# A change to a kernel

A Trainium2 kernel in raw Bass. Each change is traced through the code before it is run; then its result is given, and at the end why.

## The inputs

From the reference program:

~~~python
D_MODEL = 1024
BATCH = 1
SEQ = 512
DEPTH = 1
DEC_BATCH = 8
DEC_SEQ = 8
PAST_LEN = 1024
PAGE_SIZE = 128
HEAD_DIM = 64
MIX_WIDTH = D_MODEL
GROUP_WIDTH = MIX_WIDTH // 4
N_GROUP_HEADS = GROUP_WIDTH // HEAD_DIM
H_RWKV = N_GROUP_HEADS
H_FOX = N_GROUP_HEADS
H_MOBA = N_GROUP_HEADS
H_SB = N_GROUP_HEADS
H_ATT = H_FOX + H_MOBA + H_SB
RWKV_DECAY_RANK = 64
RWKV_A_RANK = 64
RWKV_GATE_RANK = 128
N_RWKV_COLS = 3 * GROUP_WIDTH + RWKV_DECAY_RANK + RWKV_A_RANK + RWKV_GATE_RANK
N_IN = N_RWKV_COLS + 3 * H_ATT * HEAD_DIM + H_FOX
D_FF = 4 * D_MODEL
MOBA_BLOCK = 256
MOBA_TOPK = 3
Q_BLOCK = 128
MOBA_Q_BLOCK = 64
RMS_EPS = 1e-6
RWKV_GN_EPS = 64e-5
RWKV_DECAY_OFFSET = 0.5
FORGET_BIAS = 3.0
POOL_NUM = 5
POOL_DEN = 4
kernel_name = 'hybrid_rwkv7_fox_moba_stickbreaking_step'
~~~

The reference program's inputs, by name, type and shape:

~~~text
x_prompt: float32 [1, 512, 1024]
x_sample: float32 [8, 8, 1024]
cache_kv: float32 [1, 80, 128, 2, 12, 64]
cache_logf: float32 [1, 80, 128, 4]
state_wkv: float32 [1, 8, 4, 64, 64]
state_shift: float32 [1, 8, 1024]
page_table: int32 [8, 8]
attn_norm: float32 [1, 1024]
w_in: float32 [1, 1024, 3332]
rwkv_mu: float32 [1, 1024]
rwkv_w0: float32 [1, 256]
rwkv_w_up: float32 [1, 64, 256]
rwkv_a0: float32 [1, 256]
rwkv_a_up: float32 [1, 64, 256]
rwkv_g_up: float32 [1, 128, 256]
rwkv_k_k: float32 [1, 256]
rwkv_k_a: float32 [1, 256]
rwkv_r_k: float32 [1, 4, 64]
rwkv_gn_w: float32 [1, 256]
rwkv_gn_b: float32 [1, 256]
q_norm: float32 [1, 8, 64]
k_norm: float32 [1, 8, 64]
b_forget: float32 [1, 4]
w_out: float32 [1, 1024, 1024]
mlp_norm: float32 [1, 1024]
w_mlp_up: float32 [1, 1024, 4096]
w_mlp_down: float32 [1, 4096, 1024]
~~~

## The kernel

This version passes the check below. Parts that the changes do not touch are left out, as marked.

~~~python
from contextlib import ExitStack
import numpy as np
import concourse.bass as bass
from concourse import mybir
F32 = mybir.dt.float32
I32 = mybir.dt.int32
F32R = mybir.dt.float32r
ALU = mybir.AluOpType
ACT = mybir.ActivationFunctionType
AX = mybir.AxisListType
D = 1024
SEQ, DB, DT = 512, 8, 8
NS = DB * DT
T = SEQ + NS
PAST, PAGE = 1024, 128
NPG = PAST // PAGE
# ... lines 17 to 22 left out
CH = 64
NCH = T // CH
# ... lines 25 to 31 left out
KEYS = PAST + NS
# ... lines 33 to 38 left out
K_ID, K_ONE, K_CAU, K_STR, K_ID64 = 0, 128, 256, 384, 512
K_IOTA = 576
N_CST = 580
R_SU, R_IU, R_LEV, R_L1, R_L1T, R_BM = 0, 576, 1152, 1472, 1536, 1600
N_RC = 2112
S_MASK, S_HB, S_IOTA, S_QBD = 0, 256, 512, 516
N_SC = S_QBD
NG_B = 4
A_FROM = 23
N_W = 3 * 4096 + 64
N_PC = 64
def constants():
    p = np.arange(128)
    cst = np.zeros((128, N_CST), np.float32)
# ... lines 53 to 59 left out
    rc = np.zeros((128, N_RC), np.float32)
    same = q[:, None] // DT == t[None, :] // DT
    for at, keep in ((R_SU, q[:, None] < t[None, :]), (R_IU, q[:, None] <= t[None, :])):
# ... lines 63 to 75 left out
    for g in range(2):
        for strict in range(2):
            seen = (t[None, :] % DT < r[:, None]) if strict else (t[None, :] % DT <= r[:, None])
            ok = (t[None, :] // DT == 4 * g + owner[:, None]) & seen
            c0 = S_MASK + (2 * g + strict) * 64
            sc[:, c0:c0 + 64] = np.where(ok, 0, NEG)
        for row in range(32):
# ... lines 83 to 88 left out
def build(nc, d, o):
    ctx = ExitStack()
    with ctx:
        def sb(name, shape, dt=F32):
            return ctx.enter_context(nc.sbuf_tensor(name, shape, dt))
        def sem(name):
            return ctx.enter_context(nc.semaphore(name))
        cst = sb("cst", [128, N_CST])
# ... lines 97 to 99 left out
        rc = sb("rc", [128, N_RC])
# ... lines 101 to 108 left out
        with ExitStack() as before:
            W, HM, QK, AR = (before.enter_context(nc.sbuf_tensor(n, shape, F32)) for n, shape in (
# ... lines 111 to 117 left out
        WH = sb("WH", [128, 2, 2048], F32R)
# ... lines 119 to 129 left out
        PS = ctx.enter_context(nc.psum_tensor("PS", [128, 8 * 512], F32))
# ... lines 131 to 139 left out
        def slot(n):
            if n >= 17:
                return Wf[:, 4096 + (n - 17) * 2 * T:4096 + (n - 16) * 2 * T].rearrange("p (a t) -> p a t", a=2)
            return AR[:, n, :].rearrange("p (a t) -> p a t", a=2)
        def chunked(n):
            return slot(n).rearrange("p a (c s) -> p a c s", s=CH)
# ... lines 146 to 188 left out
        S0 = X4[:, 0:1024].rearrange("p (a b i) -> p a b i", a=2, b=DB)
        hexp = X4[:, 1024:2048].rearrange("p (a b i) -> p a b i", a=2, b=DB)
        uexp = AR[:, 7, 0:1024].rearrange("p (a b i) -> p a b i", a=2, b=DB)
# ... lines 192 to 222 left out
        Z = [[ARf[:, at2 + x * KEYS:at2 + (x + 1) * KEYS] for x in range(3)], [Zw[:, 0, :], Zw[:, 1, :], X4[:, 0:KEYS]]]
        T1 = ARf[:, at1:at1 + KEYS]
# ... lines 225 to 239 left out
        G = [usf[:, 1664:2176], rc[:, 1600:2112]]
# ... lines 241 to 244 left out
        def u_form(e, low):
# ... lines 246 to 248 left out
            else:
                at = 8 * SEQ + s * 2048 + 1024 * low
                ap = U[:, at:at + 1024]
# ... lines 252 to 267 left out
        v_step = sem("v_step")
# ... lines 269 to 290 left out
        lact = sem("lact")
        lora_ps = sem("lora_ps")
        lora_ev = sem("lora_ev")
        kksq_ready = sem("kksq_ready")
        hs_ps = sem("hs_ps")
        hs_ev = sem("hs_ev")
        kkstd_ready = sem("kkstd_ready")
        bonus_in = sem("bonus_in")
        exp_in = sem("exp_in")
# ... lines 300 to 305 stand in the diff
        masked_ready = sem("masked_ready")
        logf_in = sem("logf_in")
        logf_a = sem("logf_a")
        logf_ready = sem("logf_ready")
        gnstd_ready = sem("gnstd_ready")
        rw_done = sem("rw_done")
        s1_ready = sem("s1_ready")
        lt_ps = sem("lt_ps")
# ... lines 314 to 318 left out
        sums_out = nc.dram_tensor("sums_out", [4, SEQ], F32, kind="Internal").ap()
# ... lines 320 to 394 left out
        QC = 384
        QH = QC // 2
        QW = [QC] * 5 + [QC + 4]
        P_COLS = [(N_RW, QC), (0, QC), (QC, QC), (2 * QC, N_RW - 2 * QC)]
# ... lines 399 to 409 left out
        def part(whole, i, low):
            cols = P_COLS[i][1]
            at = (i % 2) * (N_W // 2 + 32) + (0 if low else 8 * cols)
# ... lines 413 to 456 left out
        FIRST_UP = [(14336, 16384), (4608, 6656)]
        def mlp_place(ring, q):
# ... lines 459 to 461 left out
            at = FIRST_UP[q][int(ring is WH)]
# ... lines 463 to 511 left out
        def orows(name, i, c0, c1):
            t0, nr = TILES[i]
            if i < 4:
                return o[name + "_prompt"][t0:t0 + nr, c0:c1]
            return o[name + "_sample"][:, c0:c1]
        def pair(n, width=2 * 288):
            return PS[:, n * 1024:(n + 1) * 1024].rearrange("p (a t) -> p a t", a=2)[:, :, 0:width // 2]
        def page_at(eng, n):
            return bass.ds(eng.value_load(pt_sb[0:1, n:n + 1], min_val=0, max_val=d["cache_kv"].shape[1] - 1), 1)
        def halves(ap):
            return ap.rearrange("p (a t) -> p a t", a=2)
        STEPS = [(k, a) for k in ("LT", "L", "ArbT", "LkT", "ArkT", "Vt", "KQt", "BEt", "KEt") for a in (0, 1)]
        for lev in range(5):
            STEPS += [(f"{k}{lev}", a) for k in (("W", "dX", "dXT") if lev < 4 else ("W", "dXT")) for a in (0, 1)]
        STEPS += [(k, a) for k in ("T1", "HT", "H", "G", "MT", "N") for a in (0, 1)]
# ... lines 527 to 532 stand in the diff
        def by_act(n):
            return sum(kind in BY_ACT for kind, a in STEPS[:n])
        def evacuated(eng, n):
            if n - by_act(n):
                eng.wait_ge(c_ev, n - by_act(n))
            if by_act(n):
                eng.wait_ge(x_ev, by_act(n))
        UNITS = [(qt, j) for qt in range(3) for j in range(H_ATT // 2)] + [(3, j) for j in (0, 4, 1, 5, 2, 3)]
        NU = len(UNITS)
# ... lines 542 to 548 left out
        NB_G = DB // NG_B
# ... lines 550 to 569 left out
        ACT_ITEMS = items("""
# ... lines 571 to 580 left out
            F0 Zx4 Zx5 T0 At23 Mh0 Mh1 Wo1 Mh2 Mh3 Mh4 Mh5 Mh6 F1 Mh7 T1
# ... lines 582 to 604 left out
        def page_wait(eng, kind, s):
            at = page_slot(kind, s)
            same = [x for x in PAGES[:PAGES.index((kind, s)) + 1] if page_slot(*x) == at]
            eng.wait_ge(in_page[at], 64 * len(same))
        def load_pages(eng, kind, s):
            at = page_slot(kind, s)
# ... lines 611 to 623 left out
            for bb in range(NG_B):
                src = d["cache_kv"][0, homes[bb], :, int(kind == "V"), :, :]
                eng.dma_start(ring4[at][:, bb, :], src.rearrange("n t h c -> (n t) (h c)")).then_inc(in_page[at], 64 // NG_B)
# ... lines 627 to 637 left out
        def _(sp):
            for i, (t0, nr) in enumerate(TILES):
                sp.dma_start(xin[0:nr, i, :], xrows(i)).then_inc(in_x[i], 16)
                if i == 0:
                    sp.dma_start(cst[:, :], d["cst"]).then_inc(in_cst, 16)
                    sp.dma_start(prm[:, :], d["prm"]).then_inc(in_prm, 16)
                elif i == 1:
                    c0, cols = P_COLS[0]
                    for n, k in enumerate(P_PARTS):
                        sp.dma_start(piece_raw(0)[:, k, :], w_in[:, k, c0:c0 + cols]).then_inc(in_wp[n], 16)
            def load_piece(i):
                if i >= 2:
                    sp.wait_ge(*piece_used(i - 2))
                c0, cols = P_COLS[i]
                sp.dma_start(piece_raw(i), w_in[:, :, c0:c0 + cols]).then_inc(in_w[i % 2], 16)
# ... lines 653 to 666 left out
            sp.dma_start(rc[:, 0:RC_KEPT], d["rc"][:, 0:RC_KEPT]).then_inc(in_rc, 16)
# ... lines 668 to 672 left out
            sp.dma_start(knorm, d["k_norm"].rearrange("l h d -> l (h d)").to_broadcast([128, 512])).then_inc(in_kn, 16)
# ... lines 674 to 676 left out
            sp.dma_start(rc[:, RC_KEPT:], d["rc"][:, RC_KEPT:]).then_inc(in_rc, 16)
# ... lines 678 to 682 left out
            for h in range(4):
                sp.dma_start(cb[:, h, :], sums_out[h:h + 1, :].to_broadcast([128, SEQ])).then_inc(in_cb, 16)
            sp.wait_ge(in_const, 16 * 2)
            load_forgets(sp, 0, in_lf)
            sp.wait_ge(c_ps, AT["U", 1] + 1)
            load_pages(sp, "K", 0)
            sp.wait_ge(masked_ready, 2)
            sp.dma_start(rc[:, 0:N_SC], d["sc"]).then_inc(in_sc, 16)
            sp.wait_ge(c_ps, AT["Y", 1] + 1)
# ... lines 692 to 729 left out
        def _(pool):
            ADD = ALU.add
# ... lines 732 to 756 left out
            for g in (2, 3):
                pool.wait_ge(qk_normed, 5 * (g + 1))
                for i, (t0, nr) in enumerate(TILES):
                    c0 = (g - 2) * QC
# ... lines 761 to 785 left out
        def _(pe):
            mm, turn = nc.tensor.matmul, nc.tensor.transpose
            pe.wait_ge(in_cst, 16)
            def turn_row(i):
# ... lines 790 to 793 left out
                base = 2048 + (i % 2) * 1024
# ... lines 795 to 876 left out
            def turn_qk(g, tiles):
                for t in tiles:
# ... lines 879 to 887 left out
                    base = turned_bank(r) * 512
# ... lines 889 to 901 left out
            def lora_products(a):
# ... lines 903 to 908 left out
                for hf in range(2):
                    cols = slice(hf * 288, (hf + 1) * 288)
                    if a == 2:
                        for j in range(2):
                            last = mm(pair(2 + j)[:, hf, :], lora[:, 256 + j * 128:256 + (j + 1) * 128], xm[:, 7, cols],
                                      start=True, stop=True)
                        continue
                    for i, rows in enumerate((slice(0, 64), slice(64, 128))):
                        last = mm(pair(2 + i)[:, hf, :], lora[rows, a * 128:(a + 1) * 128], xm[rows, 6, cols],
# ... lines 918 to 928 left out
            for m in range(8):
                last = turn(PS[0:9, 2048 + m * 128:2048 + (m + 1) * 128], pT[:, m, SEQ - 1:T:DT], ident)
            last.then_inc(shift_ps, 1)
            tile(1, 1)
            for a, x in enumerate(((1, 2), (2, 4), (1, 3))):
# ... lines 934 to 953 left out
                turn_qk(g - 1, [4])
                tile(g, 3)
            for t in range(4):
                tile(5, t)
            pe.wait_ge(ops_ready, 1)
            pe.wait_ge(qkv_ev, 30)
            def begin(kind, a, *after):
                n = AT[kind, a]
# ... lines 962 to 1011 stand in the diff
                for c in range(1, 8):
# ... lines 1013 to 1019 stand in the diff
                    mm(PS[:, 512:768], ident, cst[:, 0:256], start=True, stop=True)
                    yield
                pe.wait_ge(masked_ready, 2)
                pe.wait_ge(in_s0, 16)
# ... lines 1024 to 1059 stand in the diff
                        out = pair(AT[kind, a] % 2)
                        for hf in range(2):
                            last = mm(out[:, hf, :], ones_head, slot(src)[:, a, hf * 288:(hf + 1) * 288], start=True, stop=True)
                        last.then_inc(c_ps, 1)
                        yield
            def log_sums(n):
                if n == 1:
                    pe.wait_ge(tr_ev, 20)
                    pe.wait_ge(logf_ready, 1)
# ... lines 1069 to 1071 left out
                    mm(PS[0:32, 2560:2560 + NS], lfx, ident[0:NS, 0:NS], start=True, stop=True).then_inc(lt_ps, 1)
            def scores(u):
# ... lines 1074 to 1082 left out
                for h in range(2):
                    rows = slice(64 * h, 64 * h + 64)
                    last = mm(PS[:, (4 + h) * 512:(4 + h) * 512 + nk], qT[rows, j, qt * 128:(qt + 1) * 128],
                              kT[rows, j, 0:nk], start=True, stop=True)
# ... lines 1087 to 1164 left out
            def times_values(g, j):
# ... lines 1166 to 1176 left out
                for x in range(3):
                    for bb in range(NG_B):
                        rows = slice(32 * bb, 32 * bb + 32)
                        cols = [(x * 256, 256)] if j < NPG or x != 1 else [(256, 128), (384, 128)]
# ... lines 1181 to 1330 left out
            def quad(i):
                r, j = i // 4 + 1, i % 4
                X, Z, Y, B = (quad_bank(i, n) for n in range(4))
                def product(n, moving, bank, start):
                    wH, wL = form(WH, n, r), form(WL, n, r)
                    for k in range(4):
                        last = mm3(PS[:, bank * 512:bank * 512 + 288], (wH[:, k, :], wL[:, k, :]),
                                   (moving[0][:, k, :], moving[1][:, k, :]), start and k == 0, k == 3, skip=not start)
                    last.then_inc(g_ps, 1)
                def plain(jj, a):
# ... lines 1341 to 1438 left out
        def _(act):
            steps = [0]
            def link(ins):
                steps[0] += 1
                ins.then_inc(a_step, 1)
                act.wait_ge(a_step, steps[0])
# ... lines 1445 to 1463 left out
            def first_high(n):
                act.wait_ge(in_wp[n], 16)
                f(piece_hi(0)[:, P_PARTS[n], :], piece_raw(0)[:, P_PARTS[n], :], ACT.Copy).then_inc(g_hi, 1)
            def second_high(n):
                piece_wait(act, 1)
                c = slice(n * 128, (n + 1) * 128)
                f(piece_hi(1)[:, :, c], piece_raw(1)[:, :, c], ACT.Copy).then_inc(g_hi, 1)
            def take_mixed(m):
                act.wait_ge(p_ps, m + 1)
                f(halves(pT[:, m, :]), pair((m + 1) % 3 + 1), ACT.Copy).then_inc(p_ready, 1)
            def take(g, t):
# ... lines 1475 to 1482 left out
                dst = ring[0:nr, g % 2, t, :]
                if g == 5:
                    rows, at = (slice(0, nr), QC) if t < 4 else (slice(64, 64 + NS), QC - QH)
                    f(logf[0:nr, 4 * t:4 * t + 4], PS[rows, bank + at:bank + at + 4], ACT.Copy)
                if t < 4:
                    f(dst, PS[0:nr, bank:bank + QC], ACT.Copy).then_inc(qkv_ev, 1)
                else:
                    f(dst[:, 0:QH], PS[0:nr, bank:bank + QH], ACT.Copy)
                    f(dst[:, QH:QC], PS[64:64 + NS, bank:bank + QC - QH], ACT.Copy).then_inc(qkv_ev, 1)
# ... lines 1492 to 1499 left out
            def deviations(g):
                act.wait_ge(sq_used, max(R_AT[g, t] for t in range(5)) + 1)
                c = g % 2
                f(qrs[:, c:c + 5], qss[:, c:c + 5], ACT.Sqrt, scale=1.0 / HD, bias=eps).then_inc(qstd_ready, 1)
            def take_lora(j):
                act.wait_ge(lora_ps, j // 2 + 1)
                if j < 4:
                    c = (C_W0, C_A0)[j % 2] + j // 2
                    dst = halves(slot((8, 9)[j % 2])[:, j // 2, :])
                    f(dst, pair(2 + j % 2), ACT.Sigmoid, bias=prm[:, c:c + 1]).then_inc(lora_ev, 1)
                else:
                    dst = halves(slot(10)[:, j % 2, :])
                    f(dst, pair(2 + j % 2), ACT.Copy).then_inc(lora_ev, 1)
# ... lines 1513 to 1565 left out
            f(slot(12), slot(12), ACT.Exp, scale=-0.5).then_inc(kkstd_ready, 1)
            act.wait_ge(exp_in, 1)
            for dst, src, sign in ((1, 1, 1.0), (2, 0, 1.0), (3, 0, -1.0), (7, 7, 1.0)):
                f(slot(dst), slot(src), ACT.Exp, scale=sign).then_inc(exp_out, 1)
# ... lines 1570 to 1588 left out
            def take_p(u):
# ... lines 1590 to 1592 left out
                for h in range(2):
                    act.wait_ge(pt_ps, 2 * u + h + 1)
                    bank = turned_at(u) + h
                    f(PTp[:, h, 0:nk], PS[:, bank * 512:bank * 512 + nk], ACT.Copy).then_inc(pt_ev, 1)
# ... lines 1597 to 1615 left out
                act.wait_ge(a_in, u + 1)
                link(f(t1, t1, ACT.Exp))
                f(t1, t1, ACT.Ln, bias=1.0).then_inc(a_mid, 1)
            def take_product(n):
                kind, a = STEPS[n]
                if kind in BY_ACT:
                    dst, scale = BY_ACT[kind]
                    act.wait_ge(c_ps, n + 1)
                    if kind == "GV":
# ... lines 1625 to 1631 stand in the diff
                    act.wait_ge(kt_used, m - 3)
                f(KTr[m % 4], PS[:, KEY_BANK[m] * 512:(KEY_BANK[m] + 1) * 512], ACT.Copy).then_inc(kt_ev, 1)
            def softplus_exp(g):
                act.wait_ge(z_low, g + 1)
                f(T1, T1, ACT.Exp).then_inc(a_step, 1)
                steps[0] += 1
            def softplus_log(g):
                act.wait_ge(a_step, steps[0])
                f(T1, T1, ACT.Ln, bias=1.0).then_inc(z_ln, 1)
# ... lines 1641 to 1656 left out
            def take_result(g):
                act.wait_ge(spv_ps, NJ * (g + 1))
                act.wait_ge(zr_ready, g + 1)
                for x in range(3):
                    src = PS[:, 6 * 512 + x * 256:6 * 512 + (x + 1) * 256]
                    scale = zinv[:, 2 * g + x:2 * g + x + 1] if x < 2 else 1.0
                    f(Ys[:, x * 256:(x + 1) * 256], src, ACT.Copy, scale=scale).then_inc(ys_ready, 1)
            def place_result(g):
                act.wait_ge(yt_ps, g + 1)
                c0 = SEQ + g * NG_B * DT
                src = PS[:, 6 * 512:6 * 512 + 6 * 128].rearrange("p (x k b h q) -> p x k b h q", x=3, k=2, b=NG_B, h=4)
                for k in range(2):
                    for hf in range(2):
                        rows = slice(64 * hf, 64 * hf + 64)
                        dst = mixT[rows, 2 + k:8:2, c0:c0 + NG_B * DT].rearrange("p x (b q) -> p x b q", b=NG_B)
                        f(dst, src[rows, :, k, :, 2 * k + hf, :], ACT.Copy).then_inc(yt_ev, 1)
            def split_out(i):
                act.wait_ge(in_wo[i], 16)
                f(out_hi[i], out_raw[i], ACT.Copy).then_inc(o_hi, 1)
            def split_mix(n):
# ... lines 1677 to 1684 left out
                f(h2H[:, j, 0:SEQ], mixT[:, j, 0:SEQ], ACT.Copy).then_inc(mix_hi, 1)
            for what, i in ACT_ITEMS:
# ... lines 1687 to 1699 left out
                elif what == "G":
                    evacuated(act, len(STEPS))
                    f(slot(14), slot(14), ACT.Exp, scale=-0.5).then_inc(gnstd_ready, 1)
# ... lines 1703 to 1717 left out
            def split_hi(q):
# ... lines 1719 to 1722 left out
                f(mlp_place(WH, q), mlp_place(Wraw, q), ACT.Copy).then_inc(w_hi, 1)
            def half_hi(r, d, h):
# ... lines 1725 to 1727 left out
                f(piece_half(WH, r, d, h), piece_half(Wraw, r, d, h), ACT.Copy).then_inc(w_hi, 1)
            def mix_form_hi(r, d):
# ... lines 1730 to 1736 left out
                f(u_form(e, False), raw_quarter(*MIX_RAW[d]), ACT.Copy).then_inc(m_hi, 1)
            split_out(2)
            split_out(3)
            def square_rows(p):
# ... lines 1741 to 1745 left out
                f(rstd[:, i:i + 1], ssq[:, i:i + 1], ACT.Sqrt, scale=1.0 / D, bias=eps).then_inc(std_ready, 1)
            def split_h2(p):
                t0, nr = TILES[OUT_TILES[p]]
                act.wait_ge(h2_f, p + 1)
                f(h2H[:, :, t0:t0 + nr], h2f[:, p % 2, :, 0:nr], ACT.Copy).then_inc(h_hi, 1)
# ... lines 1751 to 1761 left out
            def square_u(m, row, r):
                f(us_raw[:, m % 2, :], r[:, SEQ:T], ACT.Square)
                f(HL[:, row, 0:NS], r[:, SEQ:T], ACT.Square)
                f(u_raw_rows[:, row, :], r[:, 0:SEQ], ACT.Square).then_inc(u_raw, 1)
# ... lines 1766 to 1778 left out
            def copy_p1(i):
# ... lines 1780 to 1782 left out
                f(P1c, PS[:, quad_bank(i, 0) * 512:quad_bank(i, 0) * 512 + 288], ACT.Copy).then_inc(x_copied, 1)
# ... lines 1784 to 1869 left out
        def _(dve):
            steps = [0]
            def link(ins):
                steps[0] += 1
                ins.then_inc(v_step, 1)
                dve.wait_ge(v_step, steps[0])
# ... lines 1876 to 1878 left out
            MUL, ADD, SUB, MAX, MIN = ALU.mult, ALU.add, ALU.subtract, ALU.max, ALU.min
# ... lines 1880 to 1892 left out
            def take_turned(i):
                t0, nr = TILES[i]
                base = 2048 + (i % 2) * 1024
# ... lines 1896 to 1986 left out
            ts(omka, prm[:, C_KA:C_KA + 2], -1.0, 1.0, MUL, ADD).then_inc(v_step, 1)
            steps[0] += 1
            link(ts(gq, prm[:, C_QN:C_QN + 6], HD ** -0.5, None, MUL))
            def mix(m):
# ... lines 1991 to 1993 left out
                tt(x[:, 1:SEQ], p[:, 0:SEQ - 1], p[:, 1:SEQ], SUB).then_inc(v_step, 1)
                ts(x[:, 0:1], p[:, 0:1], -1.0, None, MUL).then_inc(v_step, 1)
                tt(xs4[:, :, 1:DT], ps4[:, :, 0:DT - 1], ps4[:, :, 1:DT], SUB).then_inc(v_step, 1)
                tt(xs4[:, :, 0:1], shift0[:, m, :].unsqueeze(2), ps4[:, :, 0:1], SUB).then_inc(v_step, 1)
                steps[0] += 4
                dve.wait_ge(v_step, steps[0])
# ... lines 2000 to 2002 left out
                else:
                    ins.then_inc(v_step, 1)
# ... lines 2005 to 2021 left out
            dve.wait_ge(v_step, steps[0])
# ... lines 2023 to 2086 left out
            link(copy(pc[:, :, 0:8], slot(2)[:, :, CH - 1:SEQ:CH]))
            link(copy(pc[:, :, 8:16], slot(2)[:, :, SEQ + DT - 1:T:DT]))
# ... lines 2089 to 2097 left out
            def log_sums(n):
                if n == 0:
                    dve.wait_ge(qkv_ev, 30)
                    lf3 = logf.rearrange("p (t h) -> p t h", h=4)
                    link(tt(lf3, lf3, prm[:, C_BF:C_BF + 4].unsqueeze(1).to_broadcast([128, 5, 4]), ADD))
                    ts(ftmp, logf, -1.0, SP_MAX, MUL, MIN).then_inc(logf_in, 1)
                elif n == 1:
# ... lines 2105 to 2107 left out
                    copy(lfx.rearrange("p (b h) -> p b h", b=DB),
                         logf[0:NS, 16:20].unsqueeze(1).to_broadcast([NS, DB, 4])).then_inc(lfx_ready, 1)
                else:
                    dve.wait_ge(lt_ps, 1)
                    dve.wait_ge(in_s0, 16)
                    link(ts(cT, PS[0:4, 2048:2048 + SEQ], -1.0, None, MUL))
                    nc.vector.tensor_tensor_scan(cT, onec[0:4].to_broadcast([4, SEQ]), cT, 0.0, MUL, ADD).then_inc(cT_ready, 1)
                    dve.wait_ge(in_pc, 16)
                    tt(Call[:, PAST:KEYS], PS[0:32, 2560:2560 + NS], own[0:32], MUL).then_inc(lfn_ready, 1)
                    dve.wait_ge(lfn_ready, 1)
                    causal(0, K_CAU)
            def causal(n, m):
                link(nc.vector.memset(cm[n][:, 0:384], 0.0))
                link(copy(cm[n][:, 384:512], cst[:, m:m + 128]))
            dve.wait_ge(in_rc, 16)
# ... lines 2123 to 2129 stand in the diff
                return rc[:, c0:c0 + 64].unsqueeze(1).to_broadcast([128, n, 64])
            id64 = cst[:, K_ID64:K_ID64 + 64].unsqueeze(1).to_broadcast([128, NCH, 64])
            def rwkv_steps():
                for kind, dst, m in (("LT", 0, R_SU), ("L", 2, None), ("ArbT", 11, R_IU), ("LkT", 7, R_SU), ("ArkT", 12, R_IU)):
                    for a in range(2):
                        src = take(kind, a)
                        if kind == "L":
                            dve.wait_ge(in_rc, 32)
                            link(tt(chunked(dst)[:, a], r3(src), mask64(R_L1), MUL))
                            tt(chunked(dst)[:, a], id64, chunked(dst)[:, a], SUB).then_inc(c_ev, 1)
                            yield
# ... lines 2141 to 2154 stand in the diff
                dve.wait_ge(c_ev, AT["KEt", 1] + 1 - by_act(AT["KEt", 1] + 1))
                for lev in range(5):
                    for a in range(2):
                        if lev < 4:
                            dve.wait_ge(c_ps, AT[f"W{lev}", a] + 1)
                            level_mask(lev + 1, a)
                        yield
                    for k, x in ((("dX", 2), ("dXT", 8)) if lev < 4 else (("dXT", 8),)):
                        for a in range(2):
# ... lines 2164 to 2170 stand in the diff
                    for a in range(2):
                        yield
                for a in range(2):
                    if a == 0:
                        evacuated(dve, AT["G", 1] + 1)
                    link(tt(chunked(2)[:, a, 0:8], cst[:, K_ID64:K_ID64 + 64].unsqueeze(1).to_broadcast([128, 8, 64]),
                            pc[:, a, 0:8].unsqueeze(2).to_broadcast([128, 8, 64]), MUL))
                    src = take("MT", a)
                    tt(chunked(2)[:, a, 0:8], chunked(2)[:, a, 0:8], r3(src)[:, 0:8], ADD).then_inc(c_ev, 1)
                    dve.wait_ge(in_s0, 16)
                    tt(hexp[:, a], chunked(0)[:, a, 8:9, :].to_broadcast([128, DB, 64]),
                       rc[:, R_BM:R_BM + 512].rearrange("p (b t) -> p b t", b=DB), MUL).then_inc(masked_ready, 1)
                    yield
                for a in range(2):
                    copy(slot(3)[:, a, 0:SEQ], take("N", a)[:, 0:SEQ]).then_inc(c_ev, 1)
                    if a == 1:
                        dve.wait_ge(c_ev, AT["N", 1] + 1 - by_act(AT["N", 1] + 1))
                        copy(chunked(5)[:, :, 1, :], chunked(3)[:, :, 0, :]).then_inc(s1_ready, 1)
                    yield
                for c in range(1, 8):
                    n = AT[f"seq{c}", 0]
                    dve.wait_ge(c_ps, n + 1)
                    src = PS[:, (n % 2) * 1024:(n % 2) * 1024 + 128].rearrange("p (a i) -> p a i", a=2)
                    dst = chunked(5)[:, :, c + 1, :] if c < 7 else sfin
                    tt(dst, src, chunked(3)[:, :, c, :], ADD).then_inc(c_ev, 1)
                    yield
                for a in range(2):
                    src = take("U", a)
                    link(copy(slot(9)[:, a, 0:CH], slot(19)[:, a, 0:CH]))
                    tt(slot(9)[:, a, CH:T], src[:, CH:T], slot(19)[:, a, CH:T], ADD).then_inc(c_ev, 1)
                    yield
                for a in range(2):
                    if a == 0:
                        dve.wait_ge(c_ev, AT["U", 1] + 1 - by_act(AT["U", 1] + 1))
                        for a2 in range(2):
                            bm = prm[:, C_BM:C_BM + DB].unsqueeze(2).to_broadcast([128, DB, 64])
                            link(tt(uexp[:, a2], chunked(9)[:, a2, 8:9, :].to_broadcast([128, DB, 64]), bm, MUL))
                            tt(hexp[:, a2], chunked(14)[:, a2, 8:9, :].to_broadcast([128, DB, 64]), bm,
                               MUL).then_inc(masked_ready, 1)
                    yield
                for a in range(2):
                    dve.wait_ge(c_ps, AT["Y", a] + 1)
                    link(tt(S0[:, a], S0[:, a], pc[:, a, 8:16].unsqueeze(2).to_broadcast([128, DB, 64]), MUL))
                    src = take("SS", a)
                    tt(S0[:, a], S0[:, a], src[:, 0:512].rearrange("p (b i) -> p b i", b=DB), ADD).then_inc(c_ev, 1)
                    yield
                for a in range(2):
                    dve.wait_ge(c_ps, AT["GM", a] + 1)
# ... lines 2219 to 2221 left out
                    tt(slot(14)[:, a, :], slot(6)[:, a, :], slot(6)[:, a, :], MUL).then_inc(c_ev, 1)
# ... lines 2223 to 2236 left out
            def front(u):
# ... lines 2238 to 2264 left out
                else:
                    if u == SB_FIRST:
                        causal(1, K_STR)
                    tt(x, z, cm[1][:, 512 - nk:512].unsqueeze(1).to_broadcast([128, 2, nk]), ADD).then_inc(s_ev, 1)
                    dve.wait_ge(s_ev, u + 1)
                    ts(T1p[:, :, 0:nk], x, SP_MAX, None, MIN).then_inc(a_in, 1)
            def mid(u):
# ... lines 2272 to 2280 left out
                ts(nmax[:, c:c + 2].unsqueeze(2), t1[:, :, nk - 1:nk], -1.0, None, MUL).then_inc(sb_in, 1)
# ... lines 2282 to 2296 left out
            def build_queries():
                evacuated(dve, AT["U", 1] + 1)
                link(nc.vector.memset(qbd[:, :, :, :], 0.0))
                for k in range(2):
                    for hf in range(2):
                        rows = slice(64 * hf, 64 * hf + 64)
# ... lines 2303 to 2308 left out
            def sum_forgets():
                dve.wait_ge(in_lf, 8 * DB * NPG)
                dve.wait_ge(in_lfp, 8 * DB * NPG)
                nc.vector.tensor_tensor_scan(Call, onec[0:32].to_broadcast([32, KEYS]), Call, 0.0, MUL, ADD).then_inc(call_ready, 1)
# ... lines 2313 to 2325 left out
            def take_new(g):
                dve.wait_ge(zn_ps, g + 1)
                for x in range(3):
                    c0 = S_MASK + (2 * g + (x == 2)) * 64
# ... lines 2330 to 2563 left out
            def partial_sums(i):
                r, j = i // 4 + 1, i % 4
                X, Z, Y, B = (PS[:, quad_bank(i, n) * 512:quad_bank(i, n) * 512 + 288] for n in range(4))
# ... lines 2567 to 2713 left out
def kernel(**inputs):
# ... lines 2715 to 2717 left out
    cst, rc, sc, pcst = constants()
# ... lines 2719 to 2732 left out
    arrays.update(cst=cst, rc=rc, sc=sc, pcst=pcst, prm=prm)
# ... lines 2734 to 2751 left out
~~~

## The check

Each version is built for the chip and then run in the instruction-level simulator with its race detector on. The run must end, and the outputs must be finite and agree with the reference within bounds. A version can fail by a data race, a semaphore race, a deadlock, NaN or inf, wrong values, a read of memory that it has not written, or a refusal by the build. The simulator fills memory that was never written with NaN and refuses most reads of bytes that still belong to an earlier tile.

## Change 1, to the kernel above

~~~diff
--- before.py
+++ after.py
@@ -300,6 +300,7 @@
         exp_out = sem("exp_out")
         ops_ready = sem("ops_ready")
         c_ps = sem("c_ps")
+        state_ps = sem("state_ps")
         c_ev = sem("c_ev")
         x_ev = sem("x_ev")
         ltm_ready = sem("ltm_ready")
@@ -527,6 +528,14 @@
         STEPS += [(f"seq{c}", 0) for c in range(1, 8)]
         STEPS += [(k, a) for k in ("U", "Y", "SS", "GM", "GV") for a in (0, 1)]
         AT = {s: n for n, s in enumerate(STEPS)}
+        HALVES = (slice(0, 64), slice(64, 128))
+        CHUNK_0 = 256
+        def exchanged(a, c):
+            return (c >= 4) == (a == 0)
+        def rows_of(h, a, c, inner):
+            return HALVES[h ^ int(inner and exchanged(a, c))]
+        def level_chunks(lev):
+            return NCH if lev < 2 else NCH - 1
         BY_ACT = {"Vt": (14, 1.0), "KQt": (15, 1.0), "BEt": (17, 1.0), "KEt": (18, 1.0), "T1": (9, 1.0),
                   "HT": (0, -1.0), "H": (1, -1.0), "G": (19, -1.0), "Y": (6, 1.0), "GV": (14, 1.0 / HD)}
         BY_ACT.update({f"W{lev}": (5, 1.0) for lev in range(5)})
@@ -962,50 +971,64 @@
                 need = max([AT[x, a] + 1 for x in after] + ([n - 1] if n >= 2 else []), default=0)
                 evacuated(pe, need)
                 return (n % 2) * 1024
-            def per_chunk(base, a, A, B, chunks=range(NCH), start=True, stop=True):
-                for c in chunks:
-                    for h in (slice(0, 64), slice(64, 128)):
-                        last = mm(PS[h, base + c * CH:base + (c + 1) * CH], chunked(A)[h, a, c, :],
-                                  B(h, a, c) if callable(B) else chunked(B)[h, a, c, :], start=start, stop=stop)
+            def product(base, h, a, c, A, B, frm, to, start=True, stop=True, skip=False):
+                rows = rows_of(h, a, c, frm == INNER)
+                out = PS[rows_of(h, a, c, to == INNER), base + CHUNK_0 + c * CH:base + CHUNK_0 + (c + 1) * CH]
+                return mm(out, chunked(A)[rows, a, c, :], eye(rows) if B is None else chunked(B)[rows, a, c, :],
+                          start=start, stop=stop, skip_group_check=skip)
+            def paired(chunks):
+                return sorted(chunks, key=lambda c: (c % 4 + 4 * (c == 8), c))
+            def per_chunk(base, a, A, B, frm, to, chunks=range(NCH)):
+                for c in paired(chunks):
+                    for h in range(2):
+                        last = product(base, h, a, c, A, B, frm, to)
                 return last
-            def eye(h, a, c):
-                return cst[h, K_ID:K_ID + 128][:, h]
+            def eye(rows):
+                return cst[rows, K_ID:K_ID + 128][:, rows]
+            OUTER, INNER = 0, 1
             def rwkv_products():
-                for kind, A, B in (("LT", 8, 1), ("L", 1, 8), ("ArbT", 8, 4), ("LkT", 3, 1), ("ArkT", 3, 4),
-                                   ("Vt", 6, eye), ("KQt", 1, eye), ("BEt", 9, eye), ("KEt", 5, eye)):
+                for kind, A, B, to in (("LT", 8, 1, INNER), ("L", 1, 8, INNER), ("ArbT", 8, 4, INNER), ("LkT", 3, 1, INNER),
+                                       ("ArkT", 3, 4, INNER), ("Vt", 6, None, INNER), ("KQt", 1, None, OUTER),
+                                       ("BEt", 9, None, INNER), ("KEt", 5, None, INNER)):
                     for a in range(2):
                         base = begin(kind, a)
-                        per_chunk(base, a, A, B).then_inc(c_ps, 1)
+                        per_chunk(base, a, A, B, OUTER, to).then_inc(c_ps, 1)
                         yield
                 for lev in range(5):
+                    chunks = range(level_chunks(lev))
                     for a in range(2):
                         base = begin(f"W{lev}", a, "L" if lev == 0 else f"dX{lev - 1}", "KEt")
                         pe.wait_ge(ltm_ready, 2 * lev + a + 1)
-                        per_chunk(base, a, 3, 2).then_inc(c_ps, 1)
+                        per_chunk(base, a, 3, 2, INNER, OUTER, chunks).then_inc(c_ps, 1)
                         yield
                     if lev < 4:
                         for a in range(2):
                             base = begin(f"dX{lev}", a, f"W{lev}")
-                            per_chunk(base, a, 8, 5).then_inc(c_ps, 1)
+                            per_chunk(base, a, 8, 5, OUTER, INNER, chunks).then_inc(c_ps, 1)
                             yield
                     for a in range(2):
                         base = begin(f"dXT{lev}", a, f"W{lev}")
-                        per_chunk(base, a, 5, 8).then_inc(c_ps, 1)
+                        per_chunk(base, a, 5, 8, OUTER, OUTER, chunks).then_inc(c_ps, 1)
                         yield
-                for kind, A, B, after in (("T1", 7, 14, ()), ("HT", 15, 8, ("dXT4",)), ("H", 8, 15, ()), ("G", 8, 9, ("T1",))):
+                for kind, A, B, frm, to, after in (("T1", 7, 14, INNER, OUTER, ()), ("HT", 15, 8, OUTER, OUTER, ("dXT4",)),
+                                                   ("H", 8, 15, OUTER, INNER, ()), ("G", 8, 9, OUTER, INNER, ("T1",))):
                     for a in range(2):
                         base = begin(kind, a, *after)
-                        per_chunk(base, a, A, B).then_inc(c_ps, 1)
+                        per_chunk(base, a, A, B, frm, to).then_inc(c_ps, 1)
                         yield
                 for a in range(2):
                     base = begin("MT", a, "H")
-                    per_chunk(base, a, 1, 17, range(8)).then_inc(c_ps, 1)
+                    per_chunk(base, a, 1, 17, INNER, OUTER, range(8)).then_inc(c_ps, 1)
                     yield
                 for a in range(2):
                     base = begin("N", a, "G")
-                    for c in range(8):
-                        per_chunk(base, a, 18, 14, [c], stop=False)
-                        last = per_chunk(base, a, 17, 19, [c], start=False)
+                    for c in range(4):
+                        for cc in (c, c + 4):
+                            for h in range(2):
+                                product(base, h, a, cc, 18, 14, INNER, OUTER, True, False)
+                        for cc in (c, c + 4):
+                            for h in range(2):
+                                last = product(base, h, a, cc, 17, 19, INNER, OUTER, False, True)
                     last.then_inc(c_ps, 1)
                     yield
                 pe.wait_ge(s1_ready, 1)
@@ -1013,7 +1036,7 @@
                     n = AT[f"seq{c}", 0]
                     evacuated(pe, n)
                     for a in range(2):
-                        for h in (slice(0, 64), slice(64, 128)):
+                        for h in HALVES:
                             last = mm(PS[h, (n % 2) * 1024 + a * 64:(n % 2) * 1024 + (a + 1) * 64],
                                       chunked(2)[h, a, c, :], chunked(5)[h, a, c, :], start=True, stop=True)
                     last.then_inc(c_ps, 1)
@@ -1024,36 +1047,65 @@
                 for a in range(2):
                     base = begin("U", a)
                     evacuated(pe, AT["seq7", 0] + 1)
-                    per_chunk(base, a, 0, 5, range(1, 8))
-                    for h in (slice(0, 64), slice(64, 128)):
-                        for b in range(DB):
-                            last = mm(PS[h, base + 8 * CH:base + 9 * CH], hexp[h, a, b, :], S0[h, a, b, :],
+                    per_chunk(base, a, 0, 5, OUTER, INNER, range(1, 8))
+                    at = base + CHUNK_0 + 8 * CH
+                    for b in range(DB):
+                        for h in range(2):
+                            last = mm(PS[rows_of(h, a, 8, True), at:at + CH], hexp[HALVES[h], a, b, :], S0[HALVES[h], a, b, :],
                                       start=(b == 0), stop=(b == DB - 1))
                     last.then_inc(c_ps, 1)
                     yield
+                def state_part(base, a, c, start):
+                    swapped = [x for x in range(NCH) if exchanged(a, x)]
+                    if 1 <= c < 8:
+                        for h in range(2):
+                            last = product(base, h, a, c, 5, 4, OUTER, OUTER, start, False, exchanged(a, c))
+                    elif c == 8:
+                        for b in range(DB):
+                            c0 = SEQ + b * DT
+                            for h in HALVES:
+                                last = mm(PS[h, base + CHUNK_0 + c0:base + CHUNK_0 + c0 + DT], S0[h, a, b, :],
+                                          slot(4)[h, a, c0:c0 + DT], start=False, stop=False, skip_group_check=True)
+                    if c == swapped[-1]:
+                        last.then_inc(state_ps, 1)
+                def chunk_part(base, a, c, n, start):
+                    A, B = ((9, 11), (14, 12))[n]
+                    for h in range(2):
+                        last = product(base, h, a, c, A, B, INNER, OUTER, start and n == 0, n == 1, exchanged(a, c))
+                    return last
                 for a in range(2):
                     base = begin("Y", a, "U")
-                    for c in range(NCH):
-                        per_chunk(base, a, 9, 11, [c], stop=False)
-                        if 1 <= c < 8:
-                            per_chunk(base, a, 5, 4, [c], start=False, stop=False)
-                        if c == 8:
-                            for h in (slice(0, 64), slice(64, 128)):
-                                for b in range(DB):
-                                    c0 = SEQ + b * DT
-                                    mm(PS[h, base + c0:base + c0 + DT], S0[h, a, b, :], slot(4)[h, a, c0:c0 + DT],
-                                       start=False, stop=False, skip_group_check=True)
-                        last = per_chunk(base, a, 14, 12, [c], start=False)
+                    swapped = [c for c in range(NCH) if exchanged(a, c)]
+                    plain = [c for c in range(NCH) if not exchanged(a, c)]
+                    for c in swapped:
+                        state_part(base, a, c, c == (4 if a == 0 else 1))
+                    for c in plain[0:2]:
+                        chunk_part(base, a, c, 0, True)
+                        state_part(base, a, c, False)
+                        chunk_part(base, a, c, 1, False)
+                    pe.wait_ge(state_ps, a + 1)
+                    for i in range(max(len(swapped), len(plain) - 2)):
+                        for n in range(2):
+                            if i + 2 < len(plain):
+                                last = chunk_part(base, a, plain[i + 2], n, True)
+                                if n == 0:
+                                    state_part(base, a, plain[i + 2], False)
+                            if i < len(swapped):
+                                last = chunk_part(base, a, swapped[i], n, False)
                     last.then_inc(c_ps, 1)
                     yield
                 pe.wait_ge(masked_ready, 4)
-                for a in range(2):
-                    base = begin("SS", a)
-                    for h in (slice(0, 64), slice(64, 128)):
-                        mm(PS[h, base:base + 512], chunked(17)[h, a, 8, :], uexp[h, a, :, :], start=True, stop=False)
-                        last = mm(PS[h, base:base + 512], chunked(18)[h, a, 8, :], hexp[h, a, :, :], start=False, stop=True)
-                    last.then_inc(c_ps, 1)
-                    yield
+                bases = [begin("SS", a) for a in range(2)]
+                for n, (A, wide) in enumerate(((17, uexp), (18, hexp))):
+                    for a in range(2):
+                        for h in range(2):
+                            rows = rows_of(h, a, 8, True)
+                            last = mm(PS[HALVES[h], bases[a]:bases[a] + 512], chunked(A)[rows, a, 8, :], wide[rows, a, :, :],
+                                      start=(n == 0), stop=(n == 1))
+                        if n == 1:
+                            last.then_inc(c_ps, 1)
+                yield
+                yield
                 for kind, src, after in (("GM", 6, "Y"), ("GV", 14, "GM")):
                     for a in range(2):
                         begin(kind, a, after)
@@ -1625,7 +1677,9 @@
                         act.wait_ge(c_ev, AT["GM", a] + 1 - by_act(AT["GM", a] + 1))
                         f(halves(slot(dst)[:, a, :]), pair(n % 2), ACT.Ln, scale=scale, bias=gneps).then_inc(x_ev, 1)
                     else:
-                        f(slot(dst)[:, a, :], PS[:, (n % 2) * 1024:(n % 2) * 1024 + T], ACT.Copy, scale=scale).then_inc(x_ev, 1)
+                        cols = level_chunks(int(kind[1:])) * CH if kind[0] == "W" else T
+                        at = (n % 2) * 1024 + CHUNK_0
+                        f(slot(dst)[:, a, 0:cols], PS[:, at:at + cols], ACT.Copy, scale=scale).then_inc(x_ev, 1)
             def take_keys(m):
                 act.wait_ge(kt_ps, m + 1)
                 if m >= 4:
@@ -2123,7 +2177,8 @@
             def take(kind, a):
                 n = AT[kind, a]
                 dve.wait_ge(c_ps, n + 1)
-                return PS[:, (n % 2) * 1024:(n % 2) * 1024 + T]
+                at = (n % 2) * 1024 + (0 if kind == "SS" else CHUNK_0)
+                return PS[:, at:at + T]
             def r3(ap):
                 return ap.rearrange("p (c s) -> p c s", s=CH)
             def mask64(c0, n=NCH):
@@ -2141,14 +2196,25 @@
                         else:
                             tt(slot(dst)[:, a, :], src, rc[:, m:m + T], MUL).then_inc(c_ev, 1)
                             yield
+                def first_inverse(a):
+                    plain, other = (slice(0, 4), slice(4, NCH)) if a == 0 else (slice(4, NCH), slice(0, 4))
+                    tt(chunked(8)[:, a, plain], chunked(0)[:, a, plain], mask64(R_L1T, plain.stop - plain.start),
+                       MUL).then_inc(v_step, 1)
+                    for h in range(2):
+                        here, there = HALVES[h], HALVES[1 - h]
+                        mask = rc[there, R_L1T:R_L1T + 64].unsqueeze(1).to_broadcast([64, other.stop - other.start, 64])
+                        tt(chunked(8)[here, a, other], chunked(0)[there, a, other], mask, MUL).then_inc(v_step, 1)
+                    steps[0] += 3
+                    dve.wait_ge(v_step, steps[0])
+                    link(tt(chunked(8)[:, a], id64, chunked(8)[:, a], SUB))
                 def level_mask(lev, a):
-                    tt(chunked(3)[:, a], chunked(0)[:, a], mask64(R_LEV + 64 * lev), MUL).then_inc(ltm_ready, 1)
+                    n = level_chunks(lev)
+                    tt(chunked(3)[:, a, 0:n], chunked(0)[:, a, 0:n], mask64(R_LEV + 64 * lev, n), MUL).then_inc(ltm_ready, 1)
                 for kind, dst in (("Vt", 14), ("KQt", 15), ("BEt", 17), ("KEt", 18)):
                     for a in range(2):
                         if kind in ("Vt", "KQt"):
                             if kind == "Vt":
-                                link(tt(chunked(8)[:, a], chunked(0)[:, a], mask64(R_L1T), MUL))
-                                link(tt(chunked(8)[:, a], id64, chunked(8)[:, a], SUB))
+                                first_inverse(a)
                             else:
                                 level_mask(0, a)
                         yield
@@ -2164,7 +2230,8 @@
                             src = take(f"{k}{lev}", a)
                             if x == 8 and lev < 4 or x == 2:
                                 dve.wait_ge(c_ps, AT[f"dXT{lev}", a] + 1 if x == 8 else AT[f"dX{lev}", a] + 1)
-                            tt(slot(x)[:, a, :], slot(x)[:, a, :], src, SUB).then_inc(c_ev, 1)
+                            cols = level_chunks(lev) * CH
+                            tt(slot(x)[:, a, 0:cols], slot(x)[:, a, 0:cols], src[:, 0:cols], SUB).then_inc(c_ev, 1)
                             yield
                 dve.wait_ge(c_ev, AT["dXT4", 1] + 1 - by_act(AT["dXT4", 1] + 1))
                 for kind in ("T1", "HT", "H", "G"):
~~~

### Trace

1. Hunks, in order.
 - New semaphore `state_ps`.
 - New helpers `HALVES`, `CHUNK_0 = 256`, `exchanged`, `rows_of`, `level_chunks`.
 - PE: `product`, `paired`, `per_chunk`, `eye` rewritten; every chunk product gets a source and a target layout, and levels 2 to 4 skip chunk 8.
 - PE N: chunks c and c+4 interleaved.
 - PE U, Y, SS: new row halves; Y is split into `state_part` and `chunk_part` around a `state_ps` wait; SS issues both halves of a before its first yield.
 - ACT `take_product`: offset 256, narrower W.
 - DVE `take`: offset 256 except SS.
 - DVE `first_inverse` into slot 8, `level_mask` on n chunks, dX/dXT subtraction on fewer columns.

2. PSUM geometry. Chunk c lies at base+256+64c. Chunks 0..3 take base+256..511 (first bank); chunks 4..8 take base+512..831 (second bank). No chunk crosses a bank, and 832 is below 1024. `seq` keeps offset 0 on both the PE and the DVE side, SS writes `bases[a]:bases[a] + 512` and is read at offset 0, and GM/GV use `pair`. Writers and readers agree.

3. Can two row tiles meet in one bank and quadrant? `exchanged(a, c)` is `(c >= 4) == (a == 0)`, so it is constant over each bank. For OUTER to INNER at a=0, the first bank sees row h to output h and the second sees row h to output 1-h. For INNER to OUTER the same pairs arise. Each bank half therefore has a single row tile per step, apart from Y. The Trainium skill (PSUM) says that different row tiles colliding in one bank × quadrant is an error. Steps n and n-2 share banks, but `begin` waits for n-2 to be evacuated. Closed outside Y.

4. Layout bookkeeping. LT(0), L(2), ArbT(11), LkT(7), ArkT(12), Vt(14), BEt(17), KEt(18) are INNER; KQt(15) is OUTER.
 - W: 3 and 2 (INNER) give OUTER slot 5. dX: 8, 5 OUTER give INNER, subtracted from slot 2 INNER. dXT gives OUTER into slot 8.
 - T1: 7, 14 INNER to OUTER slot 9. HT: 15, 8 OUTER to slot 0 OUTER. H: INNER slot 1. G: 8, 9 OUTER to INNER slot 19.
 - MT: 1, 17 INNER to OUTER, added to `pc`, which came from OUTER data. N: 18/14 and 17/19 INNER to OUTER.
 - U: 0, 5 OUTER to INNER, added to slot 19 INNER; chunk 0 is copied from slot 19.
 Each operand pair has equal rows. The masks served both heads on both halves, so an exchange leaves them valid.

5. `first_inverse`. a=0: chunks 0..3 straight, 4..8 crossed; a=1: 4..8 straight, 0..3 crossed. This turns INNER slot 0 into OUTER slot 8. The crossed `tt` takes both inputs from `there`, so the two SBUF inputs start in one quadrant; only the output shifts by 64. The three instructions write disjoint bytes, `steps[0] += 3` matches three increments, and `dve.wait_ge(v_step, steps[0])` precedes the in-place subtraction. Slot 8's earlier PE readers (LT, L, ArbT) finished before the DVE's `take("ArkT", 1)`. R_L1T is loaded by the `in_rc` 32 wait in L. The closing `link` precedes `level_mask`, whose `ltm_ready` gates W0 and so dX0.

6. Levels. Is chunk 8 finished after level 1? Blocks double 2, 4, 8, 16, 32, 64 over five levels; chunk 8 is masked to runs of DT = 8, so levels 2 to 4 contribute zero there. PE, ACT (`cols` 512), `level_mask` and the subtraction all use `level_chunks`. Unwritten PSUM columns for chunk 8 are not read: `src[:, 0:cols]`. `int(kind[1:])` is evaluated only for W kinds.

7. N: c=0 opens chunk 0 (first bank) and chunk 4 (second bank), on both halves; the second round accumulates with stop. The next start, c=1, comes after both closed. MT and N read back columns 0..511 only. The dummy `mm(PS[:, 512:768], ...)` in seq comes after `evacuated(pe, n)`, which for seq1 includes N's second half. It cannot clobber N.

8. U. Step numbers: 18 + 28 + 12 = 58, seq 58..64, U 65/66, Y 67/68, SS 69/70. `range(1, 8)` runs 4,1,5,2,6,3,7; chunk 8 then starts at b=0 per half and accumulates to b=7. The DVE reads `src[:, CH:T]`, so chunk 0 is not needed.

9. Y at a=0: swapped 4..8, plain 0..3. c=4 starts and clears the second bank's bits on each half; 5, 6, 7 and the eight 8-column pieces of chunk 8 find clear bits and overwrite. `last.then_inc(state_ps, 1)` fires at c=8. Chunks 0 and 1 run whole in the first bank. After the wait for 1, i=0 interleaves plain 2 with swapped 4; i=4 is swapped 8 alone, whose last matmul bumps `c_ps`. Swapped chunk parts use row 1-h onto output h, the hazard of step 3; the wait on `state_ps` orders them, and the skill's TensorE page states that matmuls complete in program order, so the last one covers the rest.

10. Y at a=1: swapped 0..3, plain 4..8. c=0 has no state; c=1 starts and clears the bank. Would chunk 0 add to stale data? Its bits were cleared by c=1's start, since the zero region is the whole bank × quadrants, so `chunk_part(…, 0, False)` overwrites. c=3 raises `state_ps` to 2. Plain 8 at i=2: start, state pieces, stop. Between its parts only swapped 2 goes out, in the other bank. `last` is bound whenever it is used. The swapped matmuls carry `skip_group_check`.

11. SS. uexp and hexp are built from INNER slots 9 and 14; rows are INNER, output OUTER, like S0. Start per bank half at n=0, accumulate at n=1. `c_ps` rises for a=0, then a=1. `begin("SS", 1)` asks for `evacuated(69)`, steps 0..68, so not SS0 itself: no self-wait. It does make SS0 wait for ACT's take of Y at a=1, earlier than before. Could ACT, between its two Y takes, wait on PE or DVE work placed after SS0? Most of the item lists that decide it are left out; nothing printed shows such a cycle. Two yields remain, so the count of turns holds.

12. Names and room. `product` and `plain` inside `quad` are local there and do not replace the new ones. `OUTER` and `INNER` are bound before any generator runs. One more semaphore is added; the full count is left out.

13. Weighing. No fault was found in layouts, banks, bits or counts. The riskiest new access is Y's swapped `chunk_part` writing a quadrant from the other row tile; `pe.wait_ge(state_ps, a + 1)` closes it. What remains is the earlier SS wait against an unseen item order. The forecast is that it passes.

Verdict before the run: it passes the check (chance of passing: 79 in 100).

### Result

The version passed the check. It also gave the right result on a Trainium2 chip.

## Why change 1 passed

A near version failed with a data race:

~~~text
PsumBankConflict: PSUM bank conflict (core 0): PE WRITE(PS) and the earlier PE WRITE(PS) both use PSUM bank 3, partitions 0-31, and nothing orders them: the earlier instruction is PE instruction #2382 and engine PE is only synchronized with PE instructions through #2327. PSUM collision: two Tensor Engine matmuls from different row tiles (stationary operands at SBUF partitions 0 and 64, tiling mode 64x64) write the same PSUM bank quadrant (partitions 0-63 and 0-63) without ordering. The PE array runs different row tiles of one tiling mode concurrently; on trn2 this is NRT error 1004 (PSUM_COLLISION) at 4 or more fp32 columns per matmul and silently wrong sums at 1-2 columns.
[cut]
~~~

From that version to this one:

~~~diff
--- before.py
+++ after.py
@@ -301,4 +301,5 @@
         ops_ready = sem("ops_ready")
         c_ps = sem("c_ps")
+        state_ps = sem("state_ps")
         c_ev = sem("c_ev")
         x_ev = sem("x_ev")
@@ -1056,13 +1057,16 @@
                     yield
                 def state_part(base, a, c, start):
+                    swapped = [x for x in range(NCH) if exchanged(a, x)]
                     if 1 <= c < 8:
                         for h in range(2):
-                            product(base, h, a, c, 5, 4, OUTER, OUTER, start, False, exchanged(a, c))
+                            last = product(base, h, a, c, 5, 4, OUTER, OUTER, start, False, exchanged(a, c))
                     elif c == 8:
                         for b in range(DB):
                             c0 = SEQ + b * DT
                             for h in HALVES:
-                                mm(PS[h, base + CHUNK_0 + c0:base + CHUNK_0 + c0 + DT], S0[h, a, b, :], slot(4)[h, a, c0:c0 + DT],
-                                   start=False, stop=False, skip_group_check=True)
+                                last = mm(PS[h, base + CHUNK_0 + c0:base + CHUNK_0 + c0 + DT], S0[h, a, b, :],
+                                          slot(4)[h, a, c0:c0 + DT], start=False, stop=False, skip_group_check=True)
+                    if c == swapped[-1]:
+                        last.then_inc(state_ps, 1)
                 def chunk_part(base, a, c, n, start):
                     A, B = ((9, 11), (14, 12))[n]
@@ -1080,4 +1084,5 @@
                         state_part(base, a, c, False)
                         chunk_part(base, a, c, 1, False)
+                    pe.wait_ge(state_ps, a + 1)
                     for i in range(max(len(swapped), len(plain) - 2)):
                         for n in range(2):
~~~

In Y, the chunks where `exchanged(a, c)` holds sum products from two row tiles, except chunk 0 at a=1, which has no state product. `state_part` reads OUTER operands, from row half h into output half h. `chunk_part` reads INNER operands, from row half 1-h into that same output half. The rule comes from the Trainium skill's PSUM page and the message: different row tiles of one tiling mode may not access one PSUM bank at once, and software must order them. Issue order on the PE queue is not enough.

The line that keeps it right is `pe.wait_ge(state_ps, a + 1)`, fed by `last.then_inc(state_ps, 1)` at the last swapped chunk. Matmuls complete in program order, so that last increment covers all earlier state products.

The near version lacked exactly these lines. Its message names two PE writes to bank 3 with stationary operands at partitions 0 and 64. Y at a=0 is step 67, so its base is 1024; its swapped chunks 4 to 8 begin at column 1536, which is bank 3. The message prints no source lines, so the pair is likely a `state_part` and a `chunk_part` matmul. Chunks 0 and 1 run before the wait harmlessly: they are plain and sit in the other bank.

No chip run of the near version is shown; the message gives error 1004 on trn2 at four or more fp32 columns per matmul. This version also passed on the chip.

The trace in hindsight. The forecast was right. Step 9 decided it: swapped chunk parts write output half h from row half 1-h, and the `state_ps` wait orders them after the state products. Steps 3 and 13 named that hazard and its guard. Recounted: U is 65 and 66, Y 67 and 68, SS 69 and 70; the a=0 Y loop makes five trips.

Step 11 left open whether the earlier SS wait could close a cycle through the left-out ACT items; the pass shows it does not. Step 4 also leaned on left-out mask constants, and step 6 on left-out level masks; the right result agrees with both.

To carry over. When a change moves half of an accumulation's operands to the other 64 partitions, list for each PSUM bank and output half the row tile of every matmul writing it. Where two row tiles of one tiling mode meet in one bank and quadrant, look for a wait or an explicit drain between them, since PE issue order does not separate them.
